# A change to a kernel

A Trainium2 kernel in raw Bass. Each change is traced through the code before it is run; then its result is given, and at the end why.

## The inputs

From the reference program:

~~~python
D_MODEL = 1024
BATCH = 1
SEQ = 512
DEPTH = 2
DEC_BATCH = 8
DEC_SEQ = 4
PAST_LEN = 256
PAGE_SIZE = 128
N_A = DEPTH // 2
N_B = DEPTH - N_A
RWKV_HEAD_DIM = 64
RWKV_HEADS = D_MODEL // RWKV_HEAD_DIM
DECAY_LORA = 64
AAA_LORA = 64
MV_LORA = 32
GATE_LORA = 160
NSA_HEADS = 16
NSA_KV_HEADS = 4
NSA_HEAD_DIM = D_MODEL // NSA_HEADS
NSA_GROUP = NSA_HEADS // NSA_KV_HEADS
CMP_STRIDE = 16
CMP_LEN = 32
CMP_R = CMP_LEN // CMP_STRIDE
CMP_HIDDEN = 256
SEL_BLOCK = 64
SEL_TOP = 16
WINDOW = 512
Q_BLOCK = 64
N_GROUPS = 4
GROUP_EXPERTS = 4
N_EXPERTS = N_GROUPS * GROUP_EXPERTS
EXPERT_TOP = 2
EXPERT_FF = 512
NORM_EPS = 1e-6
LNX_EPS = 64e-5
NEG = -1e30
kernel_name = 'yoco_rwkv7_nsa_hmoe_step'
~~~

## The kernel

This version passes the check below. Parts that the changes do not touch are left out, as marked.

~~~python
import concourse.bass as bass
from concourse import mybir
from contextlib import ExitStack
F32 = mybir.dt.float32
I32 = mybir.dt.int32
ALU = mybir.AluOpType
ACT = mybir.ActivationFunctionType
AX = mybir.AxisListType
D = 1024
KT = D // 128
SEQ = 512
DB, DS = 8, 4
NS = DB * DS
T = SEQ + NS
HALF = T // 2
NC = 1 + DB
PAIRS = 8
CH = 64
NCH = SEQ // CH
NQ = NCH // 2
G, HD, NH, HG = 4, 64, 16, 4
# ... lines 22 to 31 left out
def allocate(nc, ctx, io):
    B = Bufs()
    def sb(stack, name, shape, dt=F32):
        return stack.enter_context(nc.sbuf_tensor(name, shape, dt))
    B.ident = sb(ctx, "ident", [128, 128])
    B.ones = sb(ctx, "ones", [128, 128])
    B.upper = sb(ctx, "upper", [128, 128])
    B.zeros = sb(ctx, "zeros", [128, 256])
    B.idx = sb(ctx, "idx", [128, 16])
    B.pairs = [sb(ctx, f"pairs{l}", [128, 1], I32) for l in range(2)]
    B.eps_rms = sb(ctx, "eps_rms", [128, 1])
    B.eps_lnx = sb(ctx, "eps_lnx", [128, 1])
    B.xT = sb(ctx, "xT", [128, KT, T])
    B.fT = sb(ctx, "fT", [128, KT, T])
    B.vT = sb(ctx, "vT", [128, 5, 128])
    B.modT = sb(ctx, "modT", [128, 112, NC])
    B.coef = sb(ctx, "coef", [128, KT, NC])
    B.rstd = sb(ctx, "rstd", [128, T])
    B.tmp_s = sb(ctx, "tmp_s", [128, 2, NS])
    rw = ExitStack()
    B.blk_ones = sb(rw, "blk_ones", [128, 128])
    B.up2 = sb(rw, "up2", [128, 2, CH])
    B.low = sb(rw, "low", [128, CH])
    B.up16 = sb(rw, "up16", [128, CH])
    B.low16 = sb(rw, "low16", [128, CH])
    B.offu = {m: sb(rw, f"offu{m}", [128, CH]) for m in (16, 32)}
    B.id64 = sb(rw, "id64", [128, CH])
    B.s_up2 = sb(rw, "s_up2", [128, 2, NS])
    B.row_sel = sb(rw, "row_sel", [128, DB])
    B.row_v = sb(rw, "row_v", [128, 1])
    B.half_cols = sb(rw, "half_cols", [128, 4, KT])
    B.seg_start = sb(rw, "seg_start", [128, T])
    B.head_in = sb(rw, "head_in", [128, PAIRS, 16])
    B.mixed = sb(rw, "mixed", [128, D])
    B.mixed2 = sb(rw, "mixed2", [128, T])
    B.head_out, B.g2b = B.mixed[0:16].rearrange("k (p m) -> k p m", p=PAIRS), B.mixed[32:64]
    B.kinv, B.hg2 = B.mixed2[0:16], B.mixed2[32:64]
    B.fac = sb(rw, "fac", [128, PAIRS, NCH])
    B.facs = sb(rw, "facs", [128, PAIRS, DB])
    B.rkv = [sb(rw, f"rkv{i}", [128, KT, T]) for i in range(3)]
    B.hwa = sb(rw, "hwa", [128, T])
    B.hw, B.ha = B.hwa[0:64], B.hwa[64:128]
    B.hg = sb(rw, "hg", [128, T])
    B.wa2 = sb(rw, "wa2", [128, D])
    B.w2, B.a2 = B.wa2[0:64], B.wa2[64:128]
    B.g2 = sb(rw, "g2", [128, D])
    st = ExitStack()
    B.xt = sb(st, "xt", [128, 5, D])
    B.vs = sb(st, "vs", [128, 5, 128])
    B.low128 = sb(st, "low128", [128, 128])
    B.up128 = sb(st, "up128", [128, 2, 128])
    B.bm = {m: sb(st, f"bm{m}", [128, 128]) for m in (4, 16, 32)}
    B.cact = sb(st, "cact", [128, NC, KT])
    B.adaw = [sb(st, f"adaw{i}", [128, KT, 512]) for i in range(3)]
    B.adas = [sb(st, f"adas{i}", [NC, 512]) for i in range(2)]
    st.close()
    st = ExitStack()
    B.xx = sb(st, "xx", [128, KT, T])
    B.xm = [sb(st, f"xm{i}", [128, KT, T]) for i in range(2)]
    B.wp = [sb(st, f"wp{i}", [128, KT, 128]) for i in range(WP)]
    B.w1 = sb(st, "w1", [128, KT, 64])
    B.a1 = sb(st, "a1", [128, KT, 64])
    B.g1 = sb(st, "g1", [128, KT, 160])
    B.lasth = sb(st, "lasth", [128, NC, KT])
    B.lasto = sb(st, "lasto", [NC * KT, 128])
    st.close()
    st = ExitStack()
    B.p = {n: B.fT[:, i] for i, n in enumerate(("sg", "cum", "ta", "km", "kk", "e1", "e2", "en"))}
    B.AR = [sb(st, f"AR{i}", [128, 2, T]) for i in range(2)]
    B.BK = sb(st, "BK", [128, 2, T])
    B.tokV = [sb(st, f"tokV{i}", [128, NQ, 128]) for i in range(2)]
    B.tokk = [sb(st, f"tokk{i}", [128, NQ, 128]) for i in range(2)]
    B.tokb = [sb(st, f"tokb{i}", [128, NQ, 128]) for i in range(2)]
    B.AV = [sb(st, f"AV{i}", [128, NQ, 2, 2, HD]) for i in range(2)]
    B.U = sb(st, "U", [128, 2, NQ, CH])
# ... lines 107 to 115 stand in the diff
    B.RP = sb(st, "RP", [128, 2, NQ, CH])
    B.Y0 = sb(st, "Y0", [128, NQ, 2, HD])
    B.STh = sb(st, "STh", [128, NCH + 1, HD])
    B.yt = [sb(st, f"yt{i}", [128, 9, HD]) for i in range(2)]
    B.STs = [sb(st, f"STs{i}", [128, DB, HD]) for i in range(2)]
    B.stio = sb(st, "stio", [128, DB * 128])
    B.stin = B.stio[64:128].rearrange("i (b h j) -> i b h j", b=DB, h=2)
    B.stouts = B.stio[0:64].rearrange("i (b m) -> i b m", b=DB)
    B.stoutp = sb(st, "stoutp", [HD, 128])
    B.GT = sb(st, "GT", [128, 2, 64])
    B.XAR = sb(st, "XAR", [128, 2, 64])
    B.BKs = sb(st, "BKs", [128, HD])
    B.UV = sb(st, "UV", [128, HD])
    B.UVm = B.WU[:, 0:2].rearrange("p q h k j -> p (q h k) j")
    B.ysm = [sb(st, f"ysm{i}", [128, HD]) for i in range(2)]
    B.nmean = sb(st, "nmean", [128, 9])
    B.ssq = sb(st, "ssq", [128, 9])
    B.rstdy = sb(st, "rstdy", [128, 9])
# ... lines 134 to 137 left out
    B.ps = ctx.enter_context(nc.psum_tensor("bank", [128, 8, 512], F32))
    B.bank = [B.ps[:, i, :] for i in range(8)]
# ... lines 140 to 144 left out
    B.sem = sem
# ... lines 146 to 153 left out
def mod(B, layer, which):
    at = layer * 48 + which * KT
    return B.modT[:, at:at + KT, :]
def program(nc, io, out):
    ctx = ExitStack()
    with ctx:
        B = allocate(nc, ctx, io)
        S = B.sem
        block = ctx.enter_context(nc.Block())
        ident, bank = B.ident, B.bank
        @block.gpsimd
        def _(pool):
# ... lines 166 to 192 left out
            for h in range(2):
                keep(B.head_in[hs(h)], [[-2, PAIRS], [1, 16]], -h, 0, ALU.not_equal, 1.0)
# ... lines 195 to 197 left out
            link(pool.memset(B.seg_start[:, 0:SEQ:CH], 0.0))
# ... lines 199 to 359 left out
        def _(act):
# ... lines 361 to 369 left out
            for n in range(56):
# ... lines 371 to 382 left out
                if 32 <= n < 48 and h:
# ... lines 384 to 386 left out
                    act.activation((B.hwa, B.hg)[m % 2][:], B.rkv[1][:, m, :], ACT.Square, scale=vec(B, "k_k")[:, m:m + 1]).then_inc(S("ksq_ready"), 1)
# ... lines 388 to 391 left out
        def _(dve):
# ... lines 393 to 408 left out
            for h in range(2):
                r, c = at(h), at(h)
                dve.tensor_copy(B.up2[r], B.up128[r, :, c])
# ... lines 412 to 417 left out
            for Q in range(4):
                r = slice(32 * Q, 32 * Q + 32)
                dve.tensor_tensor(B.s_up2[r], B.up128[r, :, r], B.bm[4][r, r].unsqueeze(1).to_broadcast([32, 2, 32]), ALU.mult)
# ... lines 421 to 425 left out
            for m in (16, 32):
                dve.tensor_tensor(B.offu[m][:], B.offu[m][:], B.up2[:, 0, :], ALU.mult)
            dve.drain()
            for j in range(28):
                dve.wait_ge(S("ada_tr"), j + 1)
                bias = B.vT[:, 4, 4 * j:4 * j + 4].unsqueeze(2).to_broadcast([128, 4, NC])
# ... lines 432 to 440 left out
            hs = h[:, :, SEQ:T].rearrange("p k (b s) -> p k b s", s=DS)
            xs = B.xx[:, :, SEQ:T].rearrange("p k (b s) -> p k b s", s=DS)
            dve.tensor_tensor(xs[:, :, :, 1:DS], hs[:, :, :, 0:DS - 1], hs[:, :, :, 1:DS], ALU.subtract)
            dve.tensor_tensor(xs[:, :, :, 0], B.vT[:, 1, 0:64].rearrange("p (b k) -> p k b", k=KT), hs[:, :, :, 0], ALU.subtract)
            dve.tensor_copy(B.lasth[:, 0, :], h[:, :, SEQ - 1])
            dve.tensor_copy(B.lasth[:, 1:NC, :].rearrange("p n k -> p k n"), hs[:, :, :, DS - 1]).then_inc(S("lasth_ready"), 1)
# ... lines 447 to 460 left out
            dve.reciprocal(B.kinv, B.kinv).then_inc(S("kinv_ready"), 1)
# ... lines 462 to 464 left out
def act_norm(act, B, n):
    S = B.sem
    act.wait_ge(S("x_ready"), n) if n else act.wait_ge(S("in_ev"), 11)
    for k in range(KT):
        act.activation(B.fT[:, k], B.xT[:, k], ACT.Square).then_inc(S("norm_sq"), 1)
    act.wait_ge(S("norm_mm"), n + 1)
    for h in range(2):
        ins = act.activation(B.rstd[:, half(h)], B.bank[h][:, 0:HALF], ACT.Sqrt, bias=B.eps_rms[:, 0:1], scale=1.0 / D)
    ins.then_inc(S("norm_rt"), 1)
def act_scale(act, B, i, shift):
    S = B.sem
    for k in range(KT):
        act.wait_ge(S("norm_x"), KT * i + k + 1)
        x = B.fT[:, k, 0:SEQ]
        ins = act.activation(x, x, ACT.Identity, bias=shift[:, k, 0:1], scale=B.coef[:, k, 0:1])
    ins.then_inc(S("norm_rt"), 1)
def pe_norm_sum(pe, B, n):
    S = B.sem
# ... lines 483 to 487 left out
def dve_norm(dve, B, n, i, gain, shift, scale):
    S = B.sem
    g = vec(B, gain)
    if scale is not None:
        dve.scalar_tensor_tensor(out=B.coef[:], in0=scale, scalar=1.0, in1=g.unsqueeze(2).to_broadcast([128, KT, NC]),
                                 op0=ALU.add, op1=ALU.mult)
    if n is not None:
        dve.wait_ge(S("norm_rt"), ROOT_AT[n])
        dve.reciprocal(B.rstd[:], B.rstd[:])
    dve.drain()
    if scale is None:
# ... lines 499 to 502 left out
    for k in range(KT):
        dve.tensor_tensor(B.fT[:, k], B.xT[:, k], B.rstd[:], ALU.mult).then_inc(S("norm_x"), 1)
    dve.drain()
    fs = B.fT[:, :, SEQ:T].rearrange("p k (b s) -> p k b s", s=DS)
    dve.tensor_tensor(fs, fs, B.coef[:, :, 1:NC].unsqueeze(3).to_broadcast([128, KT, DB, DS]), ALU.mult)
    dve.drain()
    dve.tensor_tensor(fs, fs, shift[:, :, 1:NC].unsqueeze(3).to_broadcast([128, KT, DB, DS]), ALU.add)
    dve.wait_ge(S("norm_rt"), SCALED_AT[i])
    dve.drain()
# ... lines 512 to 517 stand in the diff
    return slice(i * w, (i + 1) * w)
def chunk(q, r):
    return slice((2 * q + r) * CH, (2 * q + r + 1) * CH)
def pe_rwkv(pe, B):
# ... lines 522 to 535 stand in the diff
    for it in range(-1, PAIRS + 2):
# ... lines 537 to 551 stand in the diff
def dve_rwkv(dve, B):
    S = B.sem
    dve.wait_ge(S("rkv_ev"), 56)
    dve.memset(B.STh[:, 0], 0.0)
    dve.memset(B.XAR[:], 0.0)
    dve.memset(B.GT[:], 0.0)
    dve.drain()
    for Q in (1, 3):
        r = slice(32 * Q, 32 * Q + 32)
        dve.tensor_copy(B.GT[r, :, 32:64], B.ident[r, r].unsqueeze(1).to_broadcast([32, 2, 32]))
    for it in range(-1, PAIRS + 2):
        a, b, c, d = it + 1, it, it - 1, it - 2
        for s in range(8):
            dve.drain()
            if 0 <= b < PAIRS:
                dve_inverse(dve, B, b, s)
            if 0 <= c < PAIRS:
                dve_post(dve, B, c, s)
            if a < PAIRS:
                dve_prep(dve, B, a, s)
            if 0 <= b < PAIRS:
                dve_sample(dve, B, b, s)
            if 0 <= c < PAIRS and 3 <= s <= 5:
                dve_chunk(dve, B, c, 2 * s - 4)
            if 0 <= d < PAIRS:
                dve_tail(dve, B, d, s)
def pe_first(pe, B, a, c, d, s):
    S, bank, ident = B.sem, B.bank, B.ident
    prep = a < PAIRS
    cs = slice(a * 128, (a + 1) * 128)
    if prep and s == 0:
        if a == 0:
            pe.wait_ge(S("lora2_loaded"), 64)
            pe.wait_ge(S("kinv_ready"), 1)
        if a >= 1:
            pe.wait_ge(S("st_in"), a)
        if a >= 2:
            pe.wait_ge(S("st_out_s_ev"), a - 1)
# ... lines 590 to 594 left out
    if prep and s == 1:
# ... lines 596 to 599 left out
    if prep and s == 2:
# ... lines 601 to 605 left out
    if prep and s == 4:
        pe.wait_ge(S("tok_ev"), 2 * a + 1)
        pe.wait_ge(S("prep_dve"), 6 * a + 6)
        for i in range(2):
            for q in range(NQ):
                mm = pe.transpose(bank[5 + i][:, at(q, 128)], B.BK[:, i, at(q, 128)], ident[:])
        mm.then_inc(S("tok_mm"), 1)
    if prep and s == 5:
        pe.wait_ge(S("gram_ev"), 3 * a + 1)
        for q, h, r in UNITS4:
            mm = pe.matmul(bank[5 + h][hs(r), at(q, 128)], B.BK[hs(h), 0, chunk(q, r)], B.AR[a % 2][hs(h), :, chunk(q, r)], start=True, stop=True)
# ... lines 617 to 629 stand in the diff
            mm = pe.matmul(bank[5 + h][:, 0:HALF], B.g2b[:, cd], B.hg2[:, half(h)], start=False, stop=True)
        mm.then_inc(S("tail_mm"), 1)
def pe_second(pe, B, a, b, c, d, s):
    S, bank, ident = B.sem, B.bank, B.ident
    prep = a < PAIRS
    cs = slice(a * 128, (a + 1) * 128)
    if prep and s == 0:
        pe.wait_ge(S("prep_act"), 4 * a + 1)
        for h in range(2):
            mm = pe.matmul(bank[5 + h][:, 0:HALF], B.a2[:, cs], B.ha[:, half(h)], start=True, stop=True)
        mm.then_inc(S("prep_mm"), 1)
    if prep and s == 3:
        pe.wait_ge(S("prep_dve"), 6 * a + 4)
        pe.wait_ge(S("prep_dve"), 6 * a + 5)
        for i, src in enumerate([B.rkv[2][:, a], B.AR[a % 2][:, 0]]):
            for q in range(NQ):
                mm = pe.transpose(bank[5 + i][:, at(q, 128)], src[:, at(q, 128)], ident[:])
        mm.then_inc(S("tok_mm"), 1)
    if prep and s == 4:
        pe.wait_ge(S("tok_ev"), 2 * a + 2)
        for q, h, r in UNITS4:
            mm = pe.matmul(bank[5 + h][hs(r), at(q, 128)], B.BK[hs(h), 1, chunk(q, r)], B.AR[a % 2][hs(h), :, chunk(q, r)], start=True, stop=True)
            if q == NQ - 1:
                mm.then_inc(S("gram_mm"), 1)
    if 0 <= d < PAIRS and s == 5:
        if prep:
            pe.wait_ge(S("gram_ev"), 3 * a + 2)
# ... lines 657 to 663 stand in the diff
        for h in range(2):
            pe.matmul(bank[6][hs(h), 0:NS], B.yt[d % 2][hs(h), 8, :], ident[hs(h), 64 * h:64 * h + NS], start=True, stop=True).then_inc(S("tail_mm"), 1)
    if prep and s == 6:
        pe.wait_ge(S("gram_ev"), 3 * a + 3)
        pe.wait_ge(S("state_loaded"), 32 * (a + 1))
        for i in range(DB):
            mm = pe.transpose(bank[5][:, at(i)], B.stin[:, i].rearrange("i h j -> i (h j)"), ident[64:128, 64:128])
        mm.then_inc(S("st_in_mm"), 1)
    if s == 7:
        if 0 <= d < PAIRS:
            pe.wait_ge(S("pair_done"), d + 1)
        elif prep:
            pe.wait_ge(S("st_in"), a + 1)
# ... lines 677 to 679 left out
        if 0 <= b < PAIRS:
            pe.wait_ge(S("samp_ev"), 8 * (b + 1))
            for i in range(DB):
                mm = pe.transpose(bank[6 + i // 4][0:HD, at(i % 4, 128)], B.STs[b % 2][:, i], ident[:])
            mm.then_inc(S("st_out_s_mm"), 1)
def pe_inverse(pe, B, b, s):
    S, bank = B.sem, B.bank
    U, L, Lp, Tt, X, Ti = B.U, B.L, B.Lp, B.Tt[b % 2], B.X, B.Ti
    if s == 0:
        pe.wait_ge(S("gram_ev"), 3 * (b + 1))
# ... lines 690 to 694 left out
            pe.wait_ge(S("inv_act"), 5 * b + s)
        if s in (5, 7):
            pe.wait_ge(S("inv_act"), 5 * b + (s + 3) // 2)
        if s >= 2:
            pe.wait_ge(S("inv_dve"), 7 * b + s - 1)
    for q, h, r in UNITS4:
        p, i = hs(r), at(h * NQ + q)
        if s <= 2:
            if s < 2:
# ... lines 704 to 710 stand in the diff
            pe.matmul(bank[0][p, i], Tt[p, h, q], B.ident[p, p], start=True, stop=True)
            mm = pe.matmul(bank[1][p, i], L[p, h, q], Tt[p, h, q], start=True, stop=True)
        if s in (5, 7):
            mm = pe.matmul(bank[2][p, i], Ti[p, h, q], X[p, h, q], start=True, stop=True)
        if q == NQ - 1 and h == 1:
            mm.then_inc(S("inv_mm"), 1)
def act_inverse(act, B, b, s):
    S, bank = B.sem, B.bank
    flat = lambda t: t.rearrange("p h q t -> p (h q t)")
    if s in (0, 1, 2, 4, 6):
        act.wait_ge(S("inv_mm"), 16 * b + 2 * s + 2)
        if s < 2:
            act.activation(flat(B.U[:]), bank[0], ACT.Copy)
        if s == 0:
            act.activation(B.AV[b % 2][:, :, :, 1, :], bank[1].rearrange("p (h q i) -> p q h i", h=2, q=NQ), ACT.Copy)
        act.activation(flat(B.Lp[:] if s <= 2 else B.Ti), bank[2 if s <= 2 else 0], ACT.Copy).then_inc(S("inv_act"), 1)
def dve_inverse(dve, B, b, s):
    S, bank = B.sem, B.bank
# ... lines 729 to 734 left out
    if s in (4, 6):
        m = B.offu[16 if s == 4 else 32]
        dve.tensor_tensor(B.X.rearrange("p h q t -> p (h q) t"), bank[1].rearrange("p (n t) -> p n t", t=CH),
                          m[:].unsqueeze(1).to_broadcast([128, 8, CH]), ALU.mult).then_inc(S("inv_dve"), 1)
    if s in (5, 7):
        dve.tensor_tensor(Tt[:], quad(2), Tt[:], ALU.add).then_inc(S("inv_dve"), 1)
def pe_post(pe, B, c, s):
    S, bank = B.sem, B.bank
    x = c % 2
    if s == 0:
        pe.wait_ge(S("inv_dve"), 7 * (c + 1))
        pe.wait_ge(S("inv_act"), 5 * c + 1)
        if c >= 1:
            pe.wait_ge(S("post_dve"), 3 * c)
        for q, h, r in UNITS4:
            n = 2 * q + h
            mm = pe.matmul(bank[3 + n // 4][hs(r), at(n % 4, 128)], B.Tt[x][hs(r), h, q], B.AV[x][hs(r), q, h].rearrange("s k j -> s (k j)"),
                           start=True, stop=True)
            if n == 7:
# ... lines 754 to 766 stand in the diff
            mm = pe.matmul(bank[3 + r][hs(h), at(q)], B.WU[hs(r), q, h, 0], B.Rb[x][hs(r), h, q], start=True, stop=True)
            if q == NQ - 1:
                mm.then_inc(S("post_mm"), 1)
    if s == 3:
        pe.wait_ge(S("post_dve"), 3 * c + 2)
# ... lines 772 to 778 stand in the diff
    if 4 <= s <= 6:
        pe_chunk(pe, B, c, 2 * s - 5)
    if s == 7:
        pe.wait_ge(S("chunk_ev"), 7 * (c + 1))
        pe.wait_ge(S("post_act"), 2 * c + 2)
        for q, h, r in UNITS4:
            mm = pe.matmul(bank[3 + h][hs(r), at(q)], B.RP[hs(h), r, q], B.STh[hs(h), 2 * q + r], start=True, stop=True)
            if q == NQ - 1:
                mm.then_inc(S("post_mm"), 1)
def pe_chunk(pe, B, c, k):
    S = B.sem
    if k >= 2:
        pe.wait_ge(S("chunk_ev"), 7 * c + k - 1)
    for h in range(2):
        pe.matmul(B.bank[3][hs(h), 0:HD], B.At[hs(h), k % 2, k // 2], B.STh[hs(h), k], start=True, stop=True).then_inc(S("chunk_mm"), 1)
def dve_chunk(dve, B, c, k):
    S = B.sem
# ... lines 796 to 799 left out
def act_post(act, B, c, s):
    S = B.sem
    if s == 0:
        act.wait_ge(S("post_mm"), 16 * c + 2)
        act.activation(B.WU[:].rearrange("p q h k j -> p (q h k j)"), B.ps[:, 3:5, :].rearrange("p b n -> p (b n)"), ACT.Copy).then_inc(S("post_act"), 1)
    if s == 3:
        act.wait_ge(S("post_mm"), 16 * c + 12)
        act.activation(B.Y0[:].rearrange("p q h i -> p (q h i)"), B.bank[4], ACT.Copy).then_inc(S("post_act"), 1)
def dve_post(dve, B, c, s):
    S = B.sem
    x = c % 2
    pair = lambda lo: B.ps[:, 3:5, lo:lo + 256].rearrange("p r (q t) -> p r q t", q=NQ)
    if s == 1:
        dve.wait_ge(S("post_mm"), 16 * c + 6)
        dve.tensor_tensor(B.At[:].rearrange("p r q j -> p (r q) j"), B.ps[:, 3:5, 0:256].rearrange("p r (q j) -> p r q j", q=NQ),
                          B.id64[:].unsqueeze(1).to_broadcast([128, 8, HD]), ALU.add)
        fac = B.fac[:, c].rearrange("p (q r) -> p r q", r=2).unsqueeze(3).to_broadcast([128, 2, NQ, HD])
# ... lines 817 to 819 left out
    if s == 2:
        dve.wait_ge(S("post_mm"), 16 * c + 10)
# ... lines 822 to 824 left out
    if s == 7:
        dve.wait_ge(S("post_mm"), 16 * c + 16)
# ... lines 827 to 829 left out
def act_prep(act, B, a, s):
    S, P = B.sem, B.p
    both = lambda t: t.rearrange("p (h t) -> p h t", h=2)
    col = lambda i: B.half_cols[:, i, a:a + 1]
    if s == 0:
        act.wait_ge(S("prep_mm"), 4 * a + 1)
        act.activation(both(P["sg"]), B.ps[:, 5:7, 0:HALF], ACT.Tanh, bias=col(0), scale=0.5).then_inc(S("prep_act"), 1)
        if a >= 1:
            act.wait_ge(S("prep_dve"), 6 * (a - 1) + 6)
        act.activation(P["kk"], B.rkv[1][:, a], ACT.Identity, scale=vec(B, "k_k")[:, a:a + 1])
        act.wait_ge(S("prep_mm"), 4 * a + 2)
        act.activation(both(P["ta"]), B.ps[:, 5:7, 0:HALF], ACT.Tanh, bias=col(1), scale=0.5).then_inc(S("prep_act"), 1)
        act.drain()
        act.activation(P["km"], P["ta"], ACT.Identity, bias=col(3), scale=col(2)).then_inc(S("prep_act"), 1)
    if s == 1:
        act.wait_ge(S("prep_dve"), 6 * a + 1)
        act.activation(P["e1"], P["sg"], ACT.Exp, scale=-LOG_RATE)
        act.activation(P["e2"], P["cum"], ACT.Exp, scale=-LOG_RATE)
        act.activation(P["en"], P["cum"], ACT.Exp, scale=LOG_RATE)
        act.activation(B.fac[:, a], P["cum"][:, CH - 1:SEQ:CH], ACT.Exp, scale=-LOG_RATE)
        act.activation(B.facs[:, a], P["cum"][:, SEQ + DS - 1:T:DS], ACT.Exp, scale=-LOG_RATE).then_inc(S("prep_act"), 1)
    if s == 3:
        act.wait_ge(S("tok_mm"), 2 * a + 1)
        act.activation(B.tokV[a % 2][:].rearrange("p q m -> p (q m)"), B.bank[5], ACT.Copy)
        act.activation(B.AV[a % 2][:, :, :, 0, :], B.bank[6].rearrange("p (q h j) -> p q h j", q=NQ, h=2), ACT.Copy).then_inc(S("tok_ev"), 1)
    if s == 4:
        act.wait_ge(S("tok_mm"), 2 * a + 2)
        act.activation(B.tokk[a % 2][:].rearrange("p q m -> p (q m)"), B.bank[5], ACT.Copy)
        act.activation(B.tokb[a % 2][:].rearrange("p q m -> p (q m)"), B.bank[6], ACT.Copy).then_inc(S("tok_ev"), 1)
    if s == 6:
        act.wait_ge(S("st_in_mm"), a + 1)
        act.activation(B.STs[a % 2][:].rearrange("p b i -> p (b i)"), B.bank[5], ACT.Copy).then_inc(S("st_in"), 1)
def dve_prep(dve, B, a, s):
    S, P, ps = B.sem, B.p, B.ps
# ... lines 864 to 866 left out
    n8 = lambda t: t[:].rearrange("p h q t -> p (h q) t")
    m8 = lambda m: m.unsqueeze(1).to_broadcast([128, 8, CH])
    if s == 0:
        dve.wait_ge(S("prep_act"), 4 * a + 1)
        dve.tensor_scalar(P["sg"], P["sg"], 1.0, None, ALU.add)
        dve.drain()
        dve.tensor_tensor_scan(P["cum"], B.seg_start[:], P["sg"], 0.0, ALU.mult, ALU.add)
        dve.drain()
        dve.tensor_tensor(P["sg"], P["cum"], P["sg"], ALU.subtract).then_inc(S("prep_dve"), 1)
    if s == 1:
        dve.wait_ge(S("prep_act"), 4 * a + 3)
        dve.tensor_tensor(P["km"], P["km"], k, ALU.mult)
        dve.scalar_tensor_tensor(out=P["ta"], in0=P["ta"], scalar=1.0, in1=P["kk"], op0=ALU.add, op1=ALU.mult)
# ... lines 880 to 886 left out
    if s == 2:
# ... lines 888 to 891 left out
        dve.tensor_tensor(AR[:, 0, :], P["kk"], P["e1"], ALU.mult)
        dve.tensor_tensor(AR[:, 1, :], r, P["e2"], ALU.mult).then_inc(S("prep_dve"), 1)
    if s == 3:
        dve.tensor_tensor(BK[:, 0, :], P["km"], P["en"], ALU.mult)
        dve.tensor_tensor(BK[:, 1, :], P["ta"], P["en"], ALU.mult).then_inc(S("prep_dve"), 1)
    if s == 4:
        dve.wait_ge(S("gram_mm"), 12 * a + 4)
        g = ps[:, 5:7, :].rearrange("p h (q k t) -> p h q k t", q=NQ, k=2)
        dve.tensor_tensor(n8(B.U), g[:, :, :, 0], m8(B.up16[:]), ALU.mult)
        dve.tensor_tensor(n8(B.Rb[a % 2]), g[:, :, :, 1], m8(B.up2[:, 1]), ALU.mult).then_inc(S("gram_ev"), 1)
# ... lines 902 to 909 stand in the diff
        dve.tensor_tensor(n8(B.L), g, m8(B.low[:]), ALU.mult)
# ... lines 911 to 927 stand in the diff
        w, b = vec(B, "lnx_w")[:, d:d + 1], vec(B, "lnx_b")[:, d:d + 1]
        act.activation(f[:, 0:SEQ], B.bank[5], ACT.Identity, bias=b, scale=w)
        act.activation(f[:, SEQ:T], B.bank[6][:, 0:NS], ACT.Identity, bias=b, scale=w).then_inc(S("tail_act"), 1)
def dve_tail(dve, B, d, s):
    S, y = B.sem, B.yt[d % 2]
    if s == 0:
        dve.drain()
        dve.tensor_reduce(B.nmean[:], y[:], AX.X, ALU.add)
# ... lines 936 to 948 stand in the diff
        dve.tensor_tensor(B.rkv[0][:, d].rearrange("p (h t) -> p h t", h=2), B.ps[:, 5:7, 0:HALF], f.rearrange("p (h t) -> p h t", h=2),
                          ALU.mult).then_inc(S("pair_done"), 1)
def pe_sample(pe, B, b, s):
    S, bank, ident = B.sem, B.bank, B.ident
    ps, AR = bank[7], B.AR[b % 2]
    if s == 0:
        pe.wait_ge(S("st_in"), b + 1)
        if b >= 1:
            pe.wait_ge(S("st_out_s_ev"), b)
        for kind in range(2):
            for h in range(2):
                x, o = B.BK[hs(h), 1 - kind, SEQ:T], ps[64 * h + 32 * kind:64 * h + 32 * kind + 32]
                pe.matmul(o[:, 0:64], x, AR[hs(h), :, SEQ:T], start=True, stop=True)
                pe.matmul(o[:, 64:128], x, ident[hs(h), hs(h)], start=True, stop=True).then_inc(S("samp_mm"), 2)
        for h in range(2):
            pe.matmul(ps[hs(h), 128:192], B.rkv[2][hs(h), b, T - 64:T], ident[hs(h), hs(h)], start=True, stop=True)
        for i in range(DB):
            for h in range(2):
                mm = pe.matmul(ps[hs(h), 192 + 8 * i:200 + 8 * i], B.STs[b % 2][hs(h), i], AR[hs(h), :, SEQ + DS * i:SEQ + DS * i + DS],
# ... lines 968 to 970 left out
    if 1 <= s <= 4:
        pe.wait_ge(S("samp_ev"), 8 * b + s)
        for h in range(2):
            pe.matmul(ps[hs(h), 0:HD], B.XAR[hs(h), 0], ident[hs(h), hs(h)], start=True, stop=False)
            pe.matmul(ps[hs(h), 0:HD], B.GT[hs(h), 0], B.UV[hs(h)], start=False, stop=True).then_inc(S("samp_mm"), 1)
    if s == 5:
        pe.wait_ge(S("samp_ev"), 8 * b + 6)
        for h in range(2):
            pe.matmul(ps[hs(h), :], B.BKs[hs(h)], B.UVm[hs(h)].rearrange("p b i -> p (b i)"), start=True, stop=True).then_inc(S("samp_mm"), 1)
    if s == 6:
        pe.wait_ge(S("samp_ev"), 8 * b + 7)
        for h in range(2):
            pe.matmul(ps[hs(h), 0:HD], B.XAR[hs(h), 1], ident[hs(h), hs(h)], start=True, stop=False)
            pe.matmul(ps[hs(h), 0:HD], B.GT[hs(h), 1], B.UV[hs(h)], start=False, stop=True).then_inc(S("samp_mm"), 1)
def dve_sample(dve, B, b, s):
    S, ps = B.sem, B.bank[7]
# ... lines 987 to 996 left out
    if s == 4:
        dve.drain()
        dve.tensor_tensor(B.UVm, B.UV[:].unsqueeze(1).to_broadcast([128, DB, HD]), B.row_sel[:].unsqueeze(2).to_broadcast([128, DB, HD]),
                          ALU.mult).then_inc(S("samp_ev"), 1)
    if s == 5:
        st = B.STs[b % 2]
# ... lines 1003 to 1005 left out
        dve.tensor_tensor(st[:], st[:], B.facs[:, b].unsqueeze(2).to_broadcast([128, DB, HD]), ALU.mult).then_inc(S("samp_ev"), 1)
# ... lines 1007 to 1010 left out
    S = B.sem
# ... lines 1012 to 1029 left out
DOWN_REST = [(0, 0, 0, 768, 256), (1, 0, 256, 768, 128), (1, 1, 0, 896, 128), (2, 1, 128, 768, 256)]
def cols(i):
    return slice(i * 128, min((i + 1) * 128, T))
def allocate_moe(nc, B, sb):
    B.x_slots = nc.dram_tensor("x_slots", [SLOTS * C, D], F32, kind="Internal").ap()
    B.y_slots = nc.dram_tensor("y_slots", [SLOTS * C, D], F32, kind="Internal").ap()
    st = ExitStack()
    B.wr = sb(st, "wr", [128, KT, 20])
    B.br = sb(st, "br", [128, 20])
    B.lg = sb(st, "lg", [128, 5, 20])
    B.rt = {n: sb(st, f"rt_{n}", [128, 5, w]) for n, w in
            dict(gmax=1, eg=4, sum=1, rem=1, gm=4, sel=16, ing=4, v1=1, v2=1, o1=4, o2=4, in2=4, ew=1, w1=1, w2=1, eqt=4,
                 m1=16, m2=16, m=16, before=16, place=16, t16=16, over=16, pos=2).items()}
    B.pos = sb(st, "pos", [128, 5, 2], I32)
    B.cnt = {n: sb(st, f"cnt_{n}", [128, 16]) for n in ("count", "extra", "a", "b", "t", "base")}
    B.row_ok = sb(st, "row_ok", [128, 1])
    B.cmp = sb(st, "cmp", [128, SLOTS, 16])
    B.slot_ef = sb(st, "slot_ef", [128, SLOTS])
    B.slot_e = sb(st, "slot_e", [128, SLOTS], I32)
    B.pairs_f = sb(st, "pairs_f", [128, 1])
    B.ga = [sb(st, f"ga{i}", [128, D]) for i in range(4)]
    B.xs = [sb(st, f"xs{i}", [C, D]) for i in range(2)]
    B.hs = sb(st, "hs", [NS, D])
    B.ys = [sb(st, f"ys{i}", [128, YW]) for i in range(2)]
    B.xsT = sb(st, "xsT", [128, KT, C])
    B.act = sb(st, "act", [128, 3, 128])
    B.actT = sb(st, "actT", [128, 3, 128])
    B.wg = [sb(st, f"wg{i}", [128, KT, FF]) for i in range(2)]
    B.wu = [sb(st, f"wu{i}", [128, KT, FF]) for i in range(2)]
    B.wd = [sb(st, f"wd{i}", [128, 4, D]) for i in range(2)]
    B.wo = [sb(st, f"wo{i}", [128, KT, 128]) for i in range(4)]
    B.htok = B.ga + [B.hs]
# ... lines 1062 to 1065 left out
    S = B.sem
# ... lines 1067 to 1073 left out
    S = B.sem
# ... lines 1075 to 1084 left out
def add_gated(dve, B, ps, h, gate, m):
    dst = B.xT[:, m, half(h)]
    w = HALF if h == 0 else HALF - NS
    if h:
        dve.tensor_tensor(B.tmp_s[:, m % 2].rearrange("p (b s) -> p b s", s=DS), ps[:, w:HALF].rearrange("p (b s) -> p b s", s=DS),
                          gate[:, m, 1:NC].unsqueeze(2).to_broadcast([128, DB, DS]), ALU.mult)
# ... lines 1091 to 1094 left out
    S = B.sem
# ... lines 1096 to 1098 left out
def pool_zero_slots(pool, B):
    S = B.sem
    pool.wait_ge(S("last_ev"), 1)
    for rows in (B.x_slots, B.y_slots):
        for q in range(ZPARTS):
            n = min(128, SLOTS * C - q * 128)
            dst = rows[q * 128:q * 128 + n].rearrange("p (a c) -> p a c", c=256)
            pool.dma_start(dst, B.zeros[0:n].unsqueeze(1).to_broadcast([n, D // 256, 256])).then_inc(S("slots_zero"), 16)
def pool_moe(pool, B, l, regs):
    S = B.sem
# ... lines 1109 to 1125 left out
def sp_moe(sp, B, io, l, regs):
    S = B.sem
# ... lines 1128 to 1131 left out
    for src, n, w in [("moe_b_grp", 0, 4), ("moe_b_exp", 4, 16)]:
        sp.dma_start(B.br[:, n:n + w], io[src][l].rearrange("(a n) -> a n", a=1).to_broadcast([128, w])).then_inc(S("router_loaded"), 16)
# ... lines 1134 to 1166 left out
def pe_moe(pe, B, l, regs):
    S, bank, R = B.sem, B.bank, B.rt
# ... lines 1169 to 1187 left out
        mm = pe.matmul(bank[2][:, 80:96], B.ones[:], m[:, 4], start=q == 0, stop=q == 1)
# ... lines 1189 to 1197 left out
    def gate_or_up(w, ps, done):
        for k in range(KT):
# ... lines 1200 to 1203 left out
            for m in range(QT * k, QT * k + QT):
                q, kk = m // KT, m % KT
                mm = pe.matmul(ps[96:128, q * 128:(q + 1) * 128], B.xsT[:, kk, 32 * q:32 * q + 32], w[:, kk, GW:FF],
                               start=kk == 0, stop=kk == KT - 1)
# ... lines 1208 to 1210 left out
    def down(w):
        for step in range(8):
# ... lines 1213 to 1217 left out
            for m in (2 * step, 2 * step + 1):
                q, b2, at, col, n = DOWN_REST[m // 4]
                k = m % 4
                mm = pe.matmul(bank[4 + b2][96:128, at:at + n], act_piece(k, q), w[:, k, col:col + n], start=k == 0, stop=k == 3)
# ... lines 1222 to 1248 left out
    for q in range(10):
# ... lines 1250 to 1254 left out
        for k in range(4):
            kk = q % 2 * 4 + k
            mm = pe.transpose(bank[q % 8][:, k * 128:k * 128 + rows], B.ga[t % 2 * 2 + 1][0:rows, kk * 128:(kk + 1) * 128],
# ... lines 1258 to 1260 left out
    S, bank, R = B.sem, B.bank, B.rt
# ... lines 1262 to 1308 left out
def first_max(dve, R, value, top, out, n):
    dve.tensor_tensor(R["eqt"][:, :, 0:n], value, top[:].to_broadcast([128, 5, n]), ALU.is_equal)
# ... lines 1311 to 1317 left out
def dve_moe(dve, B, l, regs):
    S, bank, R, N = B.sem, B.bank, B.rt, B.cnt
# ... lines 1320 to 1327 left out
    tt(B.lg[:, 0:4], bank[2][:, 0:80].rearrange("p (t c) -> p t c", t=4), B.br[:].unsqueeze(1).to_broadcast([128, 4, 20]), ALU.add)
    tt(B.lg[0:NS, 4], bank[2][0:NS, 80:100], B.br[0:NS], ALU.add)
    dve.drain()
    dve.tensor_reduce(R["gmax"][:], B.lg[:, :, 0:4], AX.X, ALU.max)
    dve.drain()
    tt(R["eg"][:], B.lg[:, :, 0:4], R["gmax"][:].to_broadcast([128, 5, 4]), ALU.subtract).then_inc(S("route_step"), 1)
    first_max(dve, R, B.lg[:, :, 0:4], R["gmax"], R["gm"], 4)
    tt(R["sel"][:].rearrange("p t (g e) -> p t g e", g=4), B.lg[:, :, 4:20].rearrange("p t (g e) -> p t g e", g=4),
       R["gm"][:].unsqueeze(3).to_broadcast([128, 5, 4, 4]), ALU.mult)
    dve.drain()
    dve.tensor_reduce(R["ing"][:], R["sel"][:].rearrange("p t (g e) -> p t e g", g=4), AX.X, ALU.add)
    dve.drain()
    dve.tensor_reduce(R["v1"][:], R["ing"][:], AX.X, ALU.max)
# ... lines 1341 to 1344 left out
    dve.tensor_reduce(R["v2"][:], R["in2"][:], AX.X, ALU.max)
# ... lines 1346 to 1348 left out
    for m, o in [("m1", "o1"), ("m2", "o2")]:
        tt(R[m][:].rearrange("p t (g e) -> p t g e", g=4), R["gm"][:].unsqueeze(3).to_broadcast([128, 5, 4, 4]),
           R[o][:].unsqueeze(2).to_broadcast([128, 5, 4, 4]), ALU.mult)
# ... lines 1352 to 1361 left out
    dve.tensor_reduce(R["sum"][:], R["eg"][:], AX.X, ALU.add)
    dve.drain()
    dve.reciprocal(R["sum"][:], R["sum"][:])
# ... lines 1365 to 1367 left out
    dve.reciprocal(R["w1"][:], R["w1"][:])
# ... lines 1369 to 1391 left out
    tt(B.cmp[:, 0:n], upto[:].unsqueeze(1).to_broadcast([128, n, 16]), B.idx[:, 0:n].unsqueeze(2).to_broadcast([128, n, 16]), ALU.is_le)
    tt(N["base"][:], upto[:], N["extra"][:], ALU.subtract)
    dve.scalar_tensor_tensor(out=N["t"][:], in0=B.idx[:, 0:16], scalar=2.0, in1=over.to_broadcast([128, 16]), op0=ALU.mult, op1=ALU.is_lt)
    dve.drain()
    dve.tensor_reduce(B.slot_ef[:, 16:SLOTS], B.cmp[:, 0:n], AX.X, ALU.add)
    dve.tensor_reduce(B.pairs_f[:], N["t"][:], AX.X, ALU.add)
# ... lines 1398 to 1406 left out
    tt(R["place"][:], R["over"][:], N["base"][:].unsqueeze(1).to_broadcast([128, 5, 16]), ALU.mult)
    dve.drain()
    tt(R["place"][:], R["place"][:], B.idx[:, 0:16].unsqueeze(1).to_broadcast([128, 5, 16]), ALU.add)
# ... lines 1410 to 1413 left out
    for j, m in enumerate(["m1", "m2"]):
        tt(R["t16"][:], R["place"][:], R[m][:], ALU.mult)
        dve.drain()
        dve.tensor_reduce(R["pos"][:, :, j:j + 1], R["t16"][:], AX.X, ALU.add)
# ... lines 1418 to 1443 left out
    for t in range(6):
# ... lines 1445 to 1451 left out
        if t >= 1:
            for h in range(2):
# ... lines 1454 to 1461 left out
                else:
                    for k in range(4):
                        tmp = B.tmp_s[:, k % 2]
                        tt(tmp.rearrange("p (b s) -> p b s", s=DS), ps[:, k * 128:k * 128 + NS].rearrange("p (b s) -> p b s", s=DS),
                           gate[:, 4 * h + k, 1:NC].unsqueeze(2).to_broadcast([128, DB, DS]), ALU.mult)
# ... lines 1467 to 1471 left out
NCP, NCS = 31, 15
NCK = DB * NCS
# ... lines 1474 to 1514 left out
    B.kvtok = sb(kv, "kvtok", [128, 5, 1536])
    B.kT = sb(kv, "kT", [128, 2, 2, T])
    B.kcT = sb(kv, "kcT", [128, 2, NCK + NCP])
    B.vcs = sb(kv, "vcs", [NCK, G, HD])
    B.vcp = sb(kv, "vcp", [NCP, G, HD])
    B.tab = sb(kv, "tab", [128, TABLE_W])
# ... lines 1521 to 1626 left out
def pe_kv(pe, B):
# ... lines 1628 to 1639 left out
    for n in range(4):
        br, gp = n // 2, n % 2
        at = (2 + 2 * br) * 256 + gp * 128
        for t in range(4):
            mm = pe.transpose(bank[n][:, t * 128:(t + 1) * 128], B.kvtok[:, t, at:at + 128], ident[:])
        mm.then_inc(S("in_tr"), 1)
    for n in range(4):
        at = (2 + 2 * (n // 2)) * 256 + n % 2 * 128
        pe.transpose(bank[4][:, n * NS:(n + 1) * NS], B.kvtok[0:NS, 4, at:at + 128], ident[0:NS, 0:NS])
# ... lines 1649 to 1652 left out
    for z in range(2):
# ... lines 1654 to 1685 left out
        for g in range(G):
            r, gp = gslice(g)
            for part, w in [(0, NCK), (1, NCP)]:
                at = g * NCK if part == 0 else 4 * NCK + g * NCP
                for m in range(2):
                    if z == 0:
                        o = bank[5][r, gp * 151 + part * NCK:gp * 151 + part * NCK + w]
                        mm = pe.matmul(o, B.cw2[:, z, m, :], B.hid[:, m, at:at + w], start=m == 0, stop=m == 1)
                    else:
                        mm = pe.matmul(bank[5 + part][0:w, g * HD:(g + 1) * HD], B.hid[:, m, at:at + w], B.cw2[:, z, m, :],
# ... lines 1696 to 1738 left out
def pe_attend(pe, B):
    S, bank, ident = B.sem, B.bank, B.ident
    U = len(UNITS)
# ... lines 1742 to 1843 left out
    U = len(SUNITS)
# ... lines 1845 to 1854 left out
def act_kv(act, B):
# ... lines 1856 to 1870 left out
    for n in range(16):
# ... lines 1872 to 1874 left out
        act.activation(B.qT[:, n // 2, half(n % 2)], bank[n % 8][:, 0:HALF], ACT.Copy, scale=HD ** -0.5).then_inc(S("q_ev"), 1)
# ... lines 1876 to 1878 left out
    U = len(UNITS)
    for s in range(U + 2):
        if s % 4 == 3 and s > 4:
            act_store_head(act, B, s // 4 - 1)
        if s < U:
# ... lines 1884 to 1886 left out
            for br in range(2):
                v = B.sc[s % 3][:, br, 0:128 * (i + 1)]
                ins = act.activation(v, v, ACT.Exp, bias=B.nm[x][:, br:br + 1], accum_out=B.sm[x][:, br:br + 1])
# ... lines 1890 to 1906 left out
    U = len(SUNITS)
    for s in range(U + 2):
        if s < U:
            x = s % 2
            act.wait_ge(S("sc_ready"), NU + s + 1)
            for q, col in [(0, 1), (1, 2), (2, 0)]:
                v = s_probs(B, s)[q]
                ins = act.activation(v, v, ACT.Exp, bias=B.nm[x][:, col:col + 1], accum_out=B.sm[x][:, col:col + 1])
# ... lines 1915 to 1929 left out
def dve_kv(dve, B):
# ... lines 1931 to 1970 left out
    sel = table(B, "head_sel").unsqueeze(1).unsqueeze(3).to_broadcast([128, G, HG, 3])
# ... lines 1972 to 1975 left out
    for bq in range(2):
        ins = dve.tensor_reduce(B.gs[:, bq], B.gtmp[:, bq].rearrange("p (g h c) -> p g c h", g=G, h=HG), AX.X, ALU.add)
    ins.then_inc(S("gs_ready"), 1)
    dve_attend(dve, B)
def dve_attend(dve, B):
    S, bank = B.sem, B.bank
    U = len(UNITS)
    a0 = TABLE["dist_p"][0]
    for s in range(U + 1):
        if s < U:
# ... lines 1986 to 1994 left out
            dve.tensor_reduce(B.nm[x][:, 0:2], B.sc[s % 3][:, :, 0:nk], AX.X, ALU.max, negate=True).then_inc(S("sc_ready"), 1)
            if i == 0:
# ... lines 1997 to 2003 left out
                dve.tensor_reduce(B.nmc[:], C[:], AX.X, ALU.max)
                dve.drain()
                dve.tensor_tensor(C[:], C[:], B.nmc[:].unsqueeze(2).to_broadcast([128, 4, NCP]), ALU.subtract).then_inc(S("scc_ready"), 1)
        if s >= 1:
# ... lines 2008 to 2010 left out
            dve.reciprocal(B.sm[x][:, 0:2], B.sm[x][:, 0:2])
# ... lines 2012 to 2018 left out
            if i == 0:
                C = B.scc[h % 2]
                dve.wait_ge(S("expc_done"), h + 1)
                dve.tensor_reduce(B.smc[:], C[:], AX.X, ALU.add)
                dve.drain()
                dve.reciprocal(B.smc[:], B.smc[:])
# ... lines 2025 to 2029 left out
                dve.tensor_tensor(C[:], C[:], B.smc[:].unsqueeze(2).to_broadcast([128, 4, NCP]), ALU.mult).then_inc(S("pc_ready"), 1)
    U = len(SUNITS)
# ... lines 2032 to 2034 left out
    for s in range(U + 3):
        if s < U:
# ... lines 2037 to 2047 left out
            for q, col in [(0, 1), (1, 2), (2, 0)]:
                ins = dve.tensor_reduce(B.nm[x][:, col:col + 1], P[q], AX.X, ALU.max, negate=True)
            ins.then_inc(S("sc_ready"), 1)
        if s >= 1 and s - 1 < U:
# ... lines 2052 to 2054 left out
            dve.reciprocal(B.sm[x][:], B.sm[x][:])
# ... lines 2056 to 2176 left out
~~~

## The check

Each version is built for the chip and then run in the instruction-level simulator with its race detector on. The run must end, and the outputs must be finite and agree with the reference within bounds. A version can fail by a data race, a semaphore race, a deadlock, NaN or inf, wrong values, a read of memory that it has not written, or a refusal by the build. The simulator fills memory that was never written with NaN and refuses most reads of bytes that still belong to an earlier tile.

## Change 1, to the kernel above

~~~diff
--- before.py
+++ after.py
@@ -107,9 +107,11 @@
     B.Lp = sb(st, "Lp", [128, 2, NQ, CH])
     B.L = sb(st, "L", [128, 2, NQ, CH])
     B.Tt = [sb(st, f"Tt{i}", [128, 2, NQ, CH]) for i in range(2)]
+    B.ysq = sb(st, "ysq", [128, 9, HD])
     B.X, B.Ti = [B.p[n][:, 0:SEQ].rearrange("p (h q t) -> p h q t", h=2, q=NQ) for n in ("e1", "e2")]
     B.Rb = [sb(st, f"Rb{i}", [128, 2, NQ, CH]) for i in range(2)]
-    B.KR = [sb(st, f"KR{i}", [128, 2, NQ, 2, CH]) for i in range(2)]
+    B.Ak = sb(st, "Ak", [128, 2, NQ, CH])
+    B.Rk = [sb(st, f"Rk{i}", [128, 2, NQ, CH]) for i in range(2)]
     B.WU = sb(st, "WU", [128, NQ, 2, 2, HD])
     B.At = sb(st, "At", [128, 2, NQ, HD])
     B.DB = sb(st, "DB", [128, 2, NQ, HD])
@@ -512,6 +514,7 @@
     dve.nop().then_inc(S("norm_done"), 1)
 LOG_RATE = 0.5 * 2.718281828459045 ** -0.5
 UNITS4 = [(q, h, r) for q in range(NQ) for h in range(2) for r in range(2)]
+TILES4 = [(h, r) for h in range(2) for r in range(2)]
 def hs(h):
     return slice(h * HD, (h + 1) * HD)
 def at(i, w=HD):
@@ -522,14 +525,14 @@
     for it in range(-1, PAIRS + 2):
         a, b, c, d = it + 1, it, it - 1, it - 2
         for s in range(8):
-            pe_first(pe, B, a, c, d, s)
             if 0 <= b < PAIRS:
                 pe_inverse(pe, B, b, s)
             if 0 <= c < PAIRS:
                 pe_post(pe, B, c, s)
-            pe_second(pe, B, a, b, c, d, s)
+            pe_first(pe, B, a, c, d, s)
             if 0 <= b < PAIRS:
                 pe_sample(pe, B, b, s)
+            pe_second(pe, B, a, b, c, d, s)
             if 0 <= c < PAIRS and 3 <= s <= 5:
                 pe_chunk(pe, B, c, 2 * s - 4)
 def act_rwkv(act, B):
@@ -537,15 +540,13 @@
         a, b, c, d = it + 1, it, it - 1, it - 2
         for s in range(8):
             act.drain()
-            if 0 <= d < PAIRS and s == 6:
-                act_tail(act, B, d, s)
             if 0 <= b < PAIRS:
                 act_inverse(act, B, b, s)
             if 0 <= c < PAIRS:
                 act_post(act, B, c, s)
             if a < PAIRS:
                 act_prep(act, B, a, s)
-            if 0 <= d < PAIRS and s != 6:
+            if 0 <= d < PAIRS:
                 act_tail(act, B, d, s)
             if s == 7:
                 act_states(act, B, b, c)
@@ -617,13 +618,13 @@
             if q == NQ - 1:
                 mm.then_inc(S("gram_mm"), 1)
     if prep and s == 6:
-        pe.wait_ge(S("tail_act"), 3 * d + 3) if d >= 0 else pe.wait_ge(S("gram_ev"), 3 * a + 2)
+        pe.wait_ge(S("tail_act"), 2 * d + 2) if d >= 0 else pe.wait_ge(S("gram_ev"), 3 * a + 2)
         for q, h, r in UNITS4:
             mm = pe.matmul(bank[5 + h][hs(r), at(q)], B.AR[a % 2][hs(h), 0, chunk(q, r)], B.BK[hs(h), 1, chunk(q, r)], start=True, stop=True)
             if q == NQ - 1:
                 mm.then_inc(S("gram_mm"), 1)
     if 0 <= d < PAIRS and s == 7:
-        pe.wait_ge(S("st_in"), a + 1) if prep else pe.wait_ge(S("tail_act"), 3 * d + 3)
+        pe.wait_ge(S("st_in"), a + 1) if prep else pe.wait_ge(S("tail_act"), 2 * d + 2)
         cd = slice(d * 128, (d + 1) * 128)
         for h in range(2):
             pe.matmul(bank[5 + h][:, 0:HALF], B.g2[:, cd], B.hg[:, half(h)], start=True, stop=False)
@@ -657,7 +658,7 @@
         else:
             pe.wait_ge(S("st_out_s_ev"), min(b, PAIRS))
             pe.wait_ge(S("st_out_p_ev"), min(c, PAIRS))
-        pe.wait_ge(S("tail_act"), 3 * d + 2)
+        pe.wait_ge(S("tail_dve"), 2 * d + 2)
         for q in range(NQ):
             mm = pe.transpose(bank[5][:, at(q, 128)], B.yt[d % 2][:, 2 * q:2 * q + 2, :].rearrange("p h i -> p (h i)"), ident[:])
         mm.then_inc(S("tail_mm"), 1)
@@ -704,7 +705,7 @@
                 pe.matmul(bank[0][p, i], Lp[p, h, q], U[p, h, q], start=True, stop=True)
             mm = pe.matmul(bank[2][p, i], U[p, h, q], Lp[p, h, q], start=True, stop=True)
         if s == 0:
-            mm = pe.matmul(bank[1][p, i], B.KR[b % 2][p, h, q, 0], B.tokV[b % 2][p, q, hs(h)], start=True, stop=True)
+            mm = pe.matmul(bank[1][p, i], B.Ak[p, h, q], B.tokV[b % 2][p, q, hs(h)], start=True, stop=True)
         if s in (1, 2, 3):
             mm = pe.matmul(bank[1][p, i], Lp[p, h, q], Tt[p, h, q], start=True, stop=True)
         if s in (4, 6):
@@ -754,13 +755,15 @@
                 mm.then_inc(S("post_mm"), 1)
     if s == 1:
         pe.wait_ge(S("post_act"), 2 * c + 1)
-        for q, h, r in UNITS4:
-            o, p = bank[3 + r][hs(h)], hs(r)
-            pe.matmul(o[:, at(q)], B.WU[p, q, h, 0], B.tokb[x][p, q, hs(h)], start=True, stop=True)
-            pe.matmul(o[:, at(NQ + q)], B.tokk[x][p, q, hs(h)], B.tokV[x][p, q, hs(h)], start=True, stop=False)
-            mm = pe.matmul(o[:, at(NQ + q)], B.tokb[x][p, q, hs(h)], B.WU[p, q, h, 1], start=False, stop=True)
-            if q == NQ - 1:
-                mm.then_inc(S("post_mm"), 1)
+        for q in range(NQ):
+            for h, r in TILES4:
+                pe.matmul(bank[3 + r][hs(h), at(q)], B.WU[hs(r), q, h, 0], B.tokb[x][hs(r), q, hs(h)], start=True, stop=True)
+            for h, r in TILES4:
+                pe.matmul(bank[3 + r][hs(h), at(NQ + q)], B.tokk[x][hs(r), q, hs(h)], B.tokV[x][hs(r), q, hs(h)], start=True, stop=False)
+            for h, r in TILES4:
+                mm = pe.matmul(bank[3 + r][hs(h), at(NQ + q)], B.tokb[x][hs(r), q, hs(h)], B.WU[hs(r), q, h, 1], start=False, stop=True)
+                if q == NQ - 1:
+                    mm.then_inc(S("post_mm"), 1)
     if s == 2:
         pe.wait_ge(S("post_dve"), 3 * c + 1)
         for q, h, r in UNITS4:
@@ -772,7 +775,7 @@
         pe_chunk(pe, B, c, 1)
         for q, h, r in UNITS4:
             o, p = bank[4][hs(r), at(2 * q + h)], hs(r)
-            pe.matmul(o, B.KR[x][p, h, q, 1], B.tokV[x][p, q, hs(h)], start=True, stop=False)
+            pe.matmul(o, B.Rk[x][p, h, q], B.tokV[x][p, q, hs(h)], start=True, stop=False)
             mm = pe.matmul(o, B.Rb[x][p, h, q], B.WU[p, q, h, 1], start=False, stop=True)
             if q == NQ - 1 and h == 1:
                 mm.then_inc(S("post_mm"), 1)
@@ -902,8 +905,9 @@
     if s == 5:
         dve.tensor_tensor(n8(B.Tt[a % 2]), n8(B.U), m8(B.id64[:]), ALU.add)
         dve.wait_ge(S("gram_mm"), 12 * a + 8)
-        dve.tensor_tensor(B.KR[a % 2][:].rearrange("p h q k t -> p (h q) (k t)"), ps[:, 5:7, :].rearrange("p h (q t) -> p (h q) t", q=NQ),
-                          B.up2[:].rearrange("p k t -> p (k t)").unsqueeze(1).to_broadcast([128, 8, 128]), ALU.mult).then_inc(S("gram_ev"), 1)
+        g = ps[:, 5:7, :].rearrange("p h (q k t) -> p h q k t", q=NQ, k=2)
+        dve.tensor_tensor(n8(B.Ak), g[:, :, :, 0], m8(B.up2[:, 0]), ALU.mult)
+        dve.tensor_tensor(n8(B.Rk[a % 2]), g[:, :, :, 1], m8(B.up2[:, 1]), ALU.mult).then_inc(S("gram_ev"), 1)
     if s == 6:
         dve.wait_ge(S("gram_mm"), 12 * a + 12)
         g = ps[:, 5:7, 0:256].rearrange("p h (q t) -> p h q t", q=NQ)
@@ -911,17 +915,9 @@
         dve.tensor_tensor(n8(B.Lp), g, m8(B.low16[:]), ALU.mult).then_inc(S("gram_ev"), 1)
 def act_tail(act, B, d, s):
     S, y = B.sem, B.yt[d % 2]
-    if s == 3:
+    if s == 4:
         act.wait_ge(S("tail_dve"), 2 * d + 1)
-        for g in range(9):
-            act.activation(B.p["kk"][:, at(g)] if g < 8 else B.p["sg"][:, 0:HD], y[:, g], ACT.Square, accum_out=B.ssq[:, g:g + 1])
-        act.drain()
         act.activation(B.rstdy[:], B.ssq[:], ACT.Sqrt, bias=B.eps_lnx[:, 0:1], scale=1.0 / HD).then_inc(S("tail_act"), 1)
-    if s == 5:
-        act.wait_ge(S("tail_dve"), 2 * d + 2)
-        for g in range(9):
-            ins = act.activation(y[:, g], y[:, g], ACT.Identity, scale=B.rstdy[:, g:g + 1])
-        ins.then_inc(S("tail_act"), 1)
     if s == 6:
         act.wait_ge(S("tail_mm"), 4 * d + 3)
         f = y[:].rearrange("p g i -> p (g i)")
@@ -936,13 +932,19 @@
         dve.drain()
         dve.tensor_scalar(B.nmean[:], B.nmean[:], -1.0 / HD, None, ALU.mult)
         dve.drain()
-        dve.tensor_tensor(y[:], y[:], B.nmean[:].unsqueeze(2).to_broadcast([128, 9, HD]), ALU.add).then_inc(S("tail_dve"), 1)
-    if s == 4:
-        dve.wait_ge(S("tail_act"), 3 * d + 1)
-        dve.reciprocal(B.rstdy[:], B.rstdy[:]).then_inc(S("tail_dve"), 1)
+        dve.tensor_tensor(y[:], y[:], B.nmean[:].unsqueeze(2).to_broadcast([128, 9, HD]), ALU.add)
+    if s == 3:
+        dve.tensor_tensor(B.ysq[:], y[:], y[:], ALU.mult)
+        dve.drain()
+        dve.tensor_reduce(B.ssq[:], B.ysq[:], AX.X, ALU.add).then_inc(S("tail_dve"), 1)
+    if s == 5:
+        dve.wait_ge(S("tail_act"), 2 * d + 1)
+        dve.reciprocal(B.rstdy[:], B.rstdy[:])
+        dve.drain()
+        dve.tensor_tensor(y[:], y[:], B.rstdy[:].unsqueeze(2).to_broadcast([128, 9, HD]), ALU.mult).then_inc(S("tail_dve"), 1)
     if s == 7:
         f = y[:].rearrange("p g i -> p (g i)")[:, 0:T]
-        dve.wait_ge(S("tail_act"), 3 * d + 3)
+        dve.wait_ge(S("tail_act"), 2 * d + 2)
         dve.tensor_tensor(f, f, B.rkv[1][:, d], ALU.add)
         dve.wait_ge(S("tail_mm"), 4 * d + 4)
         dve.drain()
~~~

### Trace

1. The hunks in order.
   - Buffers: adds ysq [128, 9, 64]. KR (two buffers) is replaced by single Ak and double Rk.
   - TILES4 is added.
   - PE order per s becomes inverse, post, first, sample, second, chunk.
   - ACT order: act_tail at s == 6 moves from the front to after act_prep.
   - pe_first: the waits on tail_act become 2d+2 (s == 6 and s == 7).
   - pe_second s == 5: the wait becomes tail_dve 2d+2.
   - pe_inverse s == 0 reads Ak.
   - pe_post s == 1 is regrouped by q over banks 3 and 4; s == 3 reads Rk.
   - dve_prep s == 5 writes Ak and Rk from banks 5 and 6.
   - act_tail loses its Square and scaling loops; the root moves to s == 4.
   - dve_tail gains the square and sum at s == 3 and the scaling at s == 5.

2. Space. KR held 2 x 4096 = 8192 bytes per partition. Ak 2048, Rk 4096 and ysq 2304 make 8448. Growth is 256 bytes.

3. Is single Ak overwritten while still read? It is written by DVE for pair a at s = 5 of trip it = a-1, and read by `B.Ak[p, h, q]` in pe_inverse at s = 0 of trip it = a. The next write, s = 5 of trip a, follows `dve.wait_ge(S("gram_mm"), 12 * a + 8)` with the next a. Those increments come from matmuls issued after that s = 0 read, and the Trainium skill's TensorE page says matmuls complete in program order. The first read is covered by `gram_ev` 3(b+1), raised last at s = 6. Ordered on both sides.

4. Rk[a % 2]: written for pair c in trip c-1 and read at s = 3 of trip c+1. Pair c+2 rewrites it at s = 5 of trip c+1, after gram_mm from PE's s = 5, which is later than s = 3. The gram_mm count stays 4 + 4 + 4 = 12 per pair and gram_ev stays 3, since only the second of the two new products increments. Shapes: g[:, :, :, 0] is [128, 2, 4, 64], against n8 of [128, 8, 64]; the neighbouring s == 4 lines use the same slice form with n8(B.U), the same element count. Each product takes one PSUM operand, which VectorE may do.

5. pe_post s == 1: does a start clear an open group's bits? For q = 0 the four tiles write at(0), then open at(4) with start=True, then add with start=False. Between open and add in one bank and partition half, no other start runs: another r is another bank, another h is other quadrants. The next q starts after all adds. Row tile r also keeps its own bank 3 + r. post_mm still gains 4, at q = 3 in the last loop. This hunk is sound.

6. Counters of the tail. tail_act: s = 4 root gives 2d+1, s = 6 gives 2d+2. tail_dve: s = 3 gives 2d+1, s = 5 gives 2d+2. tail_mm: the transpose, two sample matmuls, and the s = 7 product make 4. All constants in the waits match these totals. Whether each wait can be met depends on queue position.

7. dve_tail data. y is centred at s = 0 and squared at s = 3; the `dve.drain()` at the head of each s lies between. ysq is written, drained, then reduced into ssq. ACT's root waits tail_dve 2d+1; the reciprocal waits tail_act 2d+1, and a drain precedes the scaling. The removed ACT squares only used sg and kk as scratch, so nothing loses a writer. Broadcast [128, 9] to [128, 9, 64] has the form already used for nmean.

8. Now the ACT move at s = 6. Take trip it = 2: a = 3, b = 2, c = 1, d = 0, the first trip with d >= 0. ACT at s = 6 runs act_inverse first: it waits inv_mm 16*2 + 14, raised by pe_inverse s = 6, now at the front of PE's s = 6. That is met if PE gets there.

9. Next ACT runs act_prep s == 6: `act.wait_ge(S("st_in_mm"), a + 1)`, that is 4. The printed increment is in pe_second s == 6, once per a: `mm.then_inc(S("st_in_mm"), 1)`. Trips before gave 3, so the fourth must come from pe_second of this trip.

10. What stands before it on PE? pe_first s == 6, called earlier in the same s: `pe.wait_ge(S("tail_act"), 2 * d + 2) if d >= 0`, so tail_act >= 2. With d = 0 the first tail in the run, the root at s = 4 gave 1. The second is raised only by act_tail s == 6, `act.activation(f[:, SEQ:T], ...).then_inc(S("tail_act"), 1)`, which now follows act_prep on ACT's queue.

11. So PE waits in pe_first for tail_act = 2; ACT would raise it after act_prep, which waits for st_in_mm = 4; PE raises that in pe_second after pe_first. The former order, `if 0 <= d < PAIRS and s == 6: act_tail` ahead of act_prep, broke this ring, since act_tail needs only tail_mm 4d+3 from s = 5. The ring is closed on every schedule, for both queues issue in order and a wait stops its own sequencer.

12. Is anything met sooner? Look at s = 5 of the same trip. pe_second waits `S("tail_dve"), 2 * d + 2` = 2, raised by dve_tail s == 5, last in DVE's s = 5. Before it DVE runs dve_chunk(c, 6). PE's product for k = 6 is `pe_chunk(pe, B, c, 2 * s - 4)`, issued after pe_second, and raises chunk_mm. The body of dve_chunk is left out, so its wait is not seen. If it waits for that product, a second ring closes here, one s earlier. Formerly the wait was on ACT's scaling, fed by DVE's s = 4 reciprocal, which lay before that chunk.

13. Moving pe_sample ahead of pe_second does serve the rest of s = 5: DVE's sample step at s = 5 lies ahead of dve_tail, and its matmuls are now issued before pe_second's wait. The chunk is what remains behind.

14. Earlier trips, it = -1 to 1, have d < 0, so pe_first s == 6 takes the gram_ev branch: 3a+2, raised by DVE's s = 5. act_prep s == 6 is then met by pe_second. No ring before it = 2.

15. Weighing. The data moves of Ak, Rk, ysq and the regrouped products stand on printed orderings. The PE and ACT queues block each other at it = 2, s = 6 by printed lines alone, with a probable PE and DVE ring at s = 5. Both are of the same kind, and no data fault is found ahead of them. The forecast is a deadlock.

Verdict before the run: it deadlocks (chance of passing: 3 in 100).

### Result

The version deadlocked.

~~~text
DeadlockException: Deadlock detected!
simulate(): machine quiescent with 46 timeline(s) still parked — deadlock:
  core 0 I-13670: parked on SemWait { wait: SyncWait { sync_type: semaphore, id: 189, ant_name: Some("inv_mm"), wait_mode: sem_ge_imm, wait_value: Some(46), wait_reg: None }, receive_overhead_ns: 8 }
  core 0 I-15782: parked on SemWait { wait: SyncWait { sync_type: semaphore, id: 198, ant_name: Some("chunk_mm"), wait_mode: sem_ge_imm, wait_value: Some(26), wait_reg: None }, receive_overhead_ns: 7 }
  core 0 I-185: parked on SemWait { wait: SyncWait { sync_type: semaphore, id: 105, ant_name: Some("route_step"), wait_mode: sem_ge_imm, wait_value: Some(4), wait_reg: None }, receive_overhead_ns: 8 }
  core 0 I-4871: parked on SemWait { wait: SyncWait { sync_type: semaphore, id: 201, ant_name: Some("tail_dve"), wait_mode: sem_ge_imm, wait_value: Some(2), wait_reg: None }, receive_overhead_ns: 29 }
[cut]
~~~

## Trying a fix

Step 12's ring: PE parks on tail_dve 2, DVE likely on chunk_mm 26 (14 + 12, c = 1, k = 6), ACT on inv_mm 46. The k = 6 product must precede pe_second. Steps 9 to 11 give the hidden ring; act_tail must precede act_prep. The message is cut.

~~~diff
--- before.py
+++ after.py
@@ -533,7 +533,7 @@
             if 0 <= b < PAIRS:
                 pe_sample(pe, B, b, s)
-            pe_second(pe, B, a, b, c, d, s)
             if 0 <= c < PAIRS and 3 <= s <= 5:
                 pe_chunk(pe, B, c, 2 * s - 4)
+            pe_second(pe, B, a, b, c, d, s)
 def act_rwkv(act, B):
     for it in range(-1, PAIRS + 2):
@@ -545,8 +545,8 @@
             if 0 <= c < PAIRS:
                 act_post(act, B, c, s)
+            if 0 <= d < PAIRS:
+                act_tail(act, B, d, s)
             if a < PAIRS:
                 act_prep(act, B, a, s)
-            if 0 <= d < PAIRS:
-                act_tail(act, B, d, s)
             if s == 7:
                 act_states(act, B, b, c)
~~~

PE now issues the k = 6 product before waiting for DVE's scaling, and ACT raises tail_act 2 before waiting for st_in_mm 4. No count or buffer changes. The even chunk products now precede the pe_second steps; their chunk_ev waits close no ring if DVE's odd chunk steps lie in dve_post, ahead of dve_prep, which is likely but left out. A race hidden by the deadlock is the smaller risk. Chance of passing: 86 in 100.

The patched version passed the check.

The pass confirms that both edits together leave no ring; neither was run alone, and the patched version was not run on a chip. The patch cures the fault. "must precede pe_second" is too strong: dve_tail ahead of dve_chunk at s = 5 would also open that ring. The ACT edit gives up the tail's place after act_prep, at s = 4 too, where no ring needs it. The forecast guessed at dve_chunk's odd steps.

## Why change 1 failed

A wait on an in-order queue can be met only if nothing ahead of its increment, on the producing queue, needs work that the waiter issues later. The rule comes from the queues' program order. Before the change PE waited at s = 5 on ACT's scaling, fed by DVE's s = 4 reciprocal, and act_tail stood ahead of act_prep at s = 6. The change put PE's wait at s = 5 on `dve_tail`'s scaling, which stands behind `dve_chunk(c, 6)` on DVE's queue, and that step waits for a product that PE issued only after `pe_second`. Such a ring would hang a chip too; the Trainium skill's page "Debugging Trainium Hangs" lists an unsatisfiable set of waits as a cause.

The trace in hindsight. The forecast was right, but it rested first on the s = 6 ring, which the first run never reached. Step 12 holds the cause of the message, left conditional because dve_chunk's body is not printed; chunk_mm 26 settles that doubt. Step 15 is false in its ranking: "The PE and ACT queues block each other at it = 2, s = 6". In fact PE stopped in s = 5, and ACT stopped in act_inverse, before act_prep. Recounted and right: 46 in step 8, st_in_mm 4 in step 9, tail_act 2 in step 10, 8192 against 8448 bytes in step 2. The ring of steps 9 to 11 follows from the printed code; the patched version does not have it.

To carry over. When a handoff moves to another engine or stage in a software pipeline with in-order queues, list for each new wait what stands before its increment on the producing queue, and whether any of that needs work the waiter issues later; follow the earliest stage first.
